# A change to a kernel

A Trainium2 kernel in raw Bass. Each change is traced through the code before it is run; then its result is given, and at the end why.

## The inputs

From the reference program:

~~~python
D_MODEL = 1024
BATCH = 1
SEQ = 1024
DEPTH = 1
CHUNK = 64
EPS = 1e-6
SB_HEADS = 8
SB_HEAD_DIM = 64
SB_WIDTH = SB_HEADS * SB_HEAD_DIM
SB_BLOCK = 128
DN_HEADS = 4
DN_HEAD_DIM = 128
DN_WIDTH = DN_HEADS * DN_HEAD_DIM
CONV_WIDTH = 4
DN_CHUNK = CHUNK
ADA_SCALE = 0.3
IN_SIZES = [SB_WIDTH] * 4 + [DN_WIDTH] * 4 + [DN_HEADS] * 2 + [D_MODEL] * 2
IN_COLS = sum(IN_SIZES)
IN_SPLITS = [int(s) for s in np.cumsum(IN_SIZES)[:-1]]
kernel_name = "hybrid_stickbreak_gated_deltanet_block"
_drawn_inputs = setup_inputs
def setup_inputs(seed: int = 0) -> dict:
    key = jax.random.key(seed)
    ks = jax.random.split(key, 16)
    f32 = jnp.float32
    D = D_MODEL
    nrm = lambda k, shape, s: jax.random.normal(k, shape, f32) * s
    dt = jnp.exp(jax.random.uniform(ks[10], (DEPTH, DN_HEADS), f32, math.log(1e-3), math.log(1e-1)))
    return {
        "x": nrm(ks[0], (BATCH, SEQ, D), 1.0),
        "c": nrm(ks[1], (BATCH, D), 1.0),
        "ada_w": nrm(ks[2], (DEPTH, D, 3 * D), ADA_SCALE * D ** -0.5),
        "ada_b": nrm(ks[3], (DEPTH, 3 * D), 0.02),
        "norm_g": 1.0 + nrm(ks[4], (DEPTH, D), 0.02),
        "w_in": nrm(ks[5], (DEPTH, D, IN_COLS), D ** -0.5),
        "sb_q_g": 1.0 + nrm(ks[6], (DEPTH, SB_HEAD_DIM), 0.02),
        "sb_k_g": 1.0 + nrm(ks[7], (DEPTH, SB_HEAD_DIM), 0.02),
        "conv_w": nrm(ks[8], (DEPTH, CONV_WIDTH, 3 * DN_WIDTH), CONV_WIDTH ** -0.5),
        "dn_a_log": jnp.log(jax.random.uniform(ks[9], (DEPTH, DN_HEADS), f32, 1.0, 16.0)),
        "dn_dt_bias": dt + jnp.log(-jnp.expm1(-dt)),
        "dn_norm_g": 1.0 + nrm(ks[11], (DEPTH, DN_HEAD_DIM), 0.02),
        "w_branch_sb": nrm(ks[12], (DEPTH, SB_WIDTH, D), SB_WIDTH ** -0.5),
        "w_branch_dn": nrm(ks[13], (DEPTH, DN_WIDTH, D), DN_WIDTH ** -0.5),
        "w_out": nrm(ks[14], (DEPTH, D, D), D ** -0.5),
    }
def setup_inputs(seed=0):
    import zlib
    import numpy as np
    out = dict(_drawn_inputs(seed))
    spreads = {}
    factors = {'ada_b': 6.337,
     'norm_g': 8.0,
     'sb_q_g': 8.0,
     'sb_k_g': 8.0,
     'dn_a_log': 6.049,
     'dn_dt_bias': 2.745,
     'dn_norm_g': 8.0}
    for name, (base, spread) in spreads.items():
        noise = np.random.default_rng([zlib.crc32(name.encode()), seed]).standard_normal(out[name].shape)
        drawn = base * np.exp(spread * noise) if base else spread * noise
        out[name] = __import__('jax').numpy.asarray(drawn.astype(out[name].dtype))
    for name, factor in factors.items():
        out[name] = (out[name] * factor).astype(out[name].dtype)
    return out
~~~

## The kernel

This version passes the check below. Parts that the changes do not touch are left out, as marked.

~~~python
from contextlib import ExitStack
import numpy as np
import concourse.bass as bass
from concourse import mybir
F32 = mybir.dt.float32
F32R = mybir.dt.float32r
ALU = mybir.AluOpType
ACT = mybir.ActivationFunctionType
X = mybir.AxisListType.X
P = 128
EPS = 1e-6
MASKED = -(2.0 ** 100)
EXP_MAX = 40.0
KB = 1024
def constants():
    a = np.arange(P)
    row, col = a[:, None], a[None, :]
    blocks = [
        row == col,
        np.ones((P, P)),
        row >= col,
        row < col,
        np.where(row > col, 0.0, MASKED),
        np.where(row <= col, 0.0, MASKED),
        row <= col,
        row > col,
    ]
    return np.concatenate([np.asarray(x, np.float32) for x in blocks], axis=1)
def hybrid_block(nc, x, c, ada_w, ada_b, norm_g, w_in, sb_q_g, sb_k_g, conv_w, dn_a_log, dn_dt_bias,
                 dn_norm_g, w_branch_sb, w_branch_dn, w_out, const, out, upto=99):
    _, S, D = x.shape
    ST, KT = S // P, D // P
    SBW, DNW = w_branch_sb.shape[1], w_branch_dn.shape[1]
    HD = sb_q_g.shape[1]
    SBH = SBW // HD
    DND = dn_norm_g.shape[1]
    DNH = DNW // DND
    TAPS = conv_w.shape[1]
    assert (S, D, HD, DND, TAPS) == (1024, 1024, 64, 128, 4) and SBW == DNW == 512
    PAIRS = SBH // 2
    CT = 3 * DNW // P
    ZT = SBW // P
    COL_SBZ = 3 * SBW
    COL_DN = 4 * SBW
    COL_DNZ = COL_DN + 3 * DNW
    COL_BA = COL_DNZ + DNW
    COL_MSB = COL_BA + 2 * DNH
    COL_MDN = COL_MSB + D
    ctx = ExitStack()
    with ctx:
        base = (nc.sbuf_base + 31) // 32 * 32
        size = (nc.sbuf_usable_end - base) // 32 * 32
        ctx.enter_context(nc.sbuf_tensor("arena", [P, size // 4], F32))
        class Region:
            def __init__(self, start, end):
                self.at, self.end = start, end
            def __call__(self, name, shape, dt=F32):
                t = nc.alloc_sbuf_tensor_at(name, shape, dt, offset=base + self.at)
                self.at += (int(np.prod(shape[1:])) * 4 + 31) // 32 * 32
                assert self.at <= self.end, (name, self.at, self.end)
                return t
        def sem(name):
            return ctx.enter_context(nc.semaphore(name))
        psum = ctx.enter_context(nc.psum_tensor("psum", [P, 8, 512], F32))
        def bank(i):
            return psum[:, i, :]
        kept = Region(0, 72 * KB)
        hhi = kept("hhi", [P, KT, S], F32R)
        hturn = Region(kept.at, kept.end)("hturn", [P, KT, S])
        hlo = kept("hlo", [P, KT, S], F32R)
        ident = kept("ident", [P, P])
        ones = kept("ones", [P, P])
        identr = kept("identr", [P, P], F32R)
        gate = kept("gate", [P, D])
        paramT = kept("paramT", [P, 89])
        V_C, V_NG, V_AB, V_CW, V_DG = 0, KT, 2 * KT, 5 * KT, 5 * KT + TAPS * CT
        ba = kept("ba", [P, ST, 2 * DNH])
        alog = kept("alog", [P, DNH])
        dtb = kept("dtb", [P, DNH])
        silu_c = kept("silu_c", [P, KT])
        eps_ap = kept("eps_ap", [P, 1])
        R0 = kept.at
        REND = size
        WB = 2 * DNH
        r = Region(R0, REND)
        rows = r("rows", [P, 3, ST, SBW])
        over_rows = Region(R0, r.at)
        xrow = over_rows("xrow", [P, ST, D])
        ada = Region(R0 + 24 * KB, R0 + 48 * KB)("ada", [P, 3, KT, 2, P])
        w1raw = r("w1raw", [P, 2, KT, 256 + WB])
        w1 = r("w1", [P, 2, 2, KT, 256 + WB], F32R)
        w1hi, w1lo = w1[:, 0], w1[:, 1]
        over_h = Region(r.at, r.at + 16 * KB)
# ... lines 94 to 100 stand in the diff
        gacc = r("gacc", [P, D])
        sq1 = r("sq1", [P, 2, SBW])
        adab = r("adab", [33, D])
        params = r("params", [89, P])
        small = lambda name, n, dt=F32: r(name, [P, n], dt)
        ss0, y0, rstd0 = small("ss0", ST), small("y0", ST), small("rstd0", ST)
        nt0 = r("nt0", [P, 2, ST // 2])
        g1, shift, ab1 = small("g1", KT), small("shift", KT), small("ab1", KT)
        ec = r("ec", [P, 2, KT])
        gain = r("gain", [P, 3, HD])
        ss1, y1 = small("ss1", ST * SBH), small("y1", ST * SBH)
        nt1 = r("nt1", [P, 2, ST * SBH])
        rstd1 = r("rstd1", [P, ST, SBH])
        r = Region(R0 + 48 * KB, R0 + 96 * KB)
        qk = r("qk", [P, 2, 3, 2, S], F32R)
        vsh = [Region(R0 + (73 + 8 * i) * KB, R0 + (81 + 8 * i) * KB)(f"vsh{i}", [P, ST, 256]) for i in range(2)]
        vE = Region(R0 + 90 * KB, R0 + 92 * KB)("vE", [ST, SBW])
        r = Region(R0 + 96 * KB, R0 + 116 * KB)
        w3raw = r("w3raw", [P, KT, P])
        w3hl = r("w3hl", [P, 2, 2, KT, P], F32R)
        w3hi, w3lo = w3hl[:, :, 0], w3hl[:, :, 1]
        rowsr = Region(R0, R0 + 48 * KB)("rowsr", [P, 3, ST, SBW], F32R)
        w3x = [rowsr[:, i, :, P:2 * P] for i in range(2)]
        zst2 = rows[:, 0, 0:4, 0:P]
        NC, NW = 4, 6
        r = Region(R0 + 108 * KB, REND)
        stick = r("stick", [P, NC, S])
        wTs = r("wTs", [P, NW - 3, 4, P])
        wT_slots = [wTs[:, i] for i in range(NW - 3)] + [rows[:, 0, 4:8, 0:P], rows[:, 1, 0:4, 0:P], rows[:, 1, 4:8, 0:P]]
        ost = r("ost", [P, 2, P])
        vTe = r("vTe", [P, PAIRS, ST])
        floor = r("floor", [P, S])
        r = Region(R0, R0 + 96 * KB)
        dnT = r("dnT", [P, CT, S])
        xpad = r("xpad", [P, 2, TAPS - 1 + S])
        cacc = r("cacc", [P, 2, S])
        low = Region(R0 + 48 * KB, R0 + 96 * KB)
        high = Region(R0 + 116 * KB, REND)
        W4 = [P, DNH, P]
        NB = ST * DNH
        zst = high("zst", [P, 2, 512])
        inv = low("inv", [P, NB, P])
        AT = low("AT", [P, ST] + W4[1:])
        X32 = low("X32", [P, NB, 32])
        T32 = low("T32", [P, NB, 32])
        bias4 = low("bias4", [P, 512], F32R)
        state = low("state", W4)
        uld = Region(low.at, low.end)("uld", [P, 2] + W4[1:], F32R)
        X64 = low("X64", [64, 2 * DNH, 64])
        T64 = low("T64", [P, 2 * DNH, 64])
        blocks = Region(high.at, high.end)("blocks", [P, 2, 32, 32])
        unused = Region(high.at, high.end)("unused", [P, 2] + W4[1:])
        rhs = high("rhs", W4)
        xs = high("xs", W4)
        xr = high("xr", W4)
        qs4 = high("qs4", W4)
        outer = Region(high.at, high.end)("outer", [P, 240])
        kr = high("kr", [P, 2] + W4[1:])
        c4raw = high("c4raw", [P, 3, P])
        small4 = lambda name, n: high(name, [P, n, ST, DNH])
        ss4, y4, rn4 = small4("ss4", 2), small4("y4", 2), small4("rn4", 2)
        nt4 = [small4(f"nt4{i}", 2) for i in range(2)]
        dec4 = small4("dec4", 3)
        c4 = small4("c4", 5)
        sso, yo, fo = small4("sso", 1), small4("yo", 1), small4("fo", 1)
        beta = high("beta", [P, ST, DNH])
        ldec = high("ldec", [P, ST, DNH])
        ldec_hi = high("ldec_hi", [P, ST, DNH], F32R)
        ldec_lo = high("ldec_lo", [P, ST, DNH])
        after = high("after", [P, P], F32R)
        tmpa = high("tmpa", [P, 2, ST, DNH])
        expa = high("expa", [P, DNH])
        r = Region(R0 + 16 * KB, R0 + 80 * KB)
        ohi = r("ohi", [P, 2 * ZT, S], F32R)
        olo = r("olo", [P, 2 * ZT, S], F32R)
        r = Region(R0 + 16 * KB, R0 + 80 * KB)
        oraw = r("oraw", [P, 2 * ZT, S])
        zraw = r("zraw", [P, 2 * ZT, S])
        sg = Region(R0 + 80 * KB, R0 + 96 * KB)("sg", [P, 2, 2, S])
        w7hi = [Region(R0, R0 + 16 * KB)("w7hi0", [P, KT, 512], F32R),
# ... lines 181 to 194 left out
        act_chain, dve_chain = sem("act_chain"), sem("dve_chain")
        chained = {}
        def link(eng, chain, ins):
            chained[chain.name] = chained.get(chain.name, 0) + 1
            ins.then_inc(chain, 1)
            eng.wait_ge(chain, chained[chain.name])
# ... lines 201 to 203 left out
        def newton(dve, total, scale, eps, y, tmp, outp, factor=1.0):
            a, b = tmp
            link(dve, dve_chain, nc.vector.tensor_scalar(a, total, scale, eps, ALU.mult, ALU.add))
            link(dve, dve_chain, nc.vector.tensor_tensor(b, y, y, ALU.mult))
            link(dve, dve_chain, nc.vector.tensor_tensor(a, a, b, ALU.mult))
            link(dve, dve_chain, nc.vector.tensor_scalar(a, a, -0.5 * factor, 1.5 * factor, ALU.mult, ALU.add))
# ... lines 210 to 223 left out
        mod_first, mod_part, mod_mm, mod_ok, hf_ok = (sem(n) for n in ("mod_first", "mod_part", "mod_mm", "mod_ok", "hf_ok"))
# ... lines 225 to 230 left out
        gate_part, gacc_ok, gate_mm = sem("gate_part"), sem("gacc_ok"), sem("gate_mm")
        ss1_ok, y1_ok, n1_ok = sem("ss1_ok"), sem("y1_ok"), sem("n1_ok")
        join_ok = sem("join_ok")
        const_v = const.rearrange("p (n q) -> p n q", q=P)
        w_v = w_in[0].rearrange("(t p) n -> p t n", p=P)
        ada_v = ada_w[0].rearrange("(t p) n -> p t n", p=P)
        x_v = x[0].rearrange("(t p) d -> p t d", p=P)
        out_v = out[0].rearrange("(t p) d -> p t d", p=P)
        NCH = 3 * SBW // 256
        FIRST = ST - 1
        WARM = 40
        def ada_of(kt):
            return ada_2[:] if kt % 3 == 2 else ada[:, (kt + 1) % 3]
        def have_ada(eng, kt):
            eng.wait_ge(ada_in[kt % 3], 32 * (kt // 3 + 1))
        def sp_0(sp):
            def load_x(i):
                sp.dma_start(xrow[:, 2 * i:2 * i + 2, :], x_v[:, 2 * i:2 * i + 2, :]).then_inc(x_in[i], 16)
            load_x(0)
            sp.dma_start(ident[:], const_v[:, 0]).then_inc(const_in, 16)
            sp.dma_start(ones[:], const_v[:, 1]).then_inc(const_in, 16)
            for row0, n, src in (
                (V_C, KT, c[0].rearrange("(t p) -> t p", p=P)),
                (V_NG, KT, norm_g[0].rearrange("(t p) -> t p", p=P)),
                (V_AB, 3 * KT, ada_b[0].rearrange("(t p) -> t p", p=P)),
                (V_CW, TAPS * CT, conv_w[0].rearrange("k (t p) -> (k t) p", p=P)),
                (V_DG, 1, dn_norm_g),
            ):
                sp.dma_start(params[row0:row0 + n, :], src).then_inc(par_in, 16)
            for i in range(1, ST // 2):
                load_x(i)
            def load_ada(kt):
                if kt == 3:
                    sp.wait_ge(mod_mm, 1)
                elif kt >= 4:
                    sp.wait_ge(mod_part, kt - 3)
                for part in range(2):
                    n0 = D * part + P * kt
                    sp.dma_start(ada_of(kt)[:, :, part], ada_v[:, :, n0:n0 + P]).then_inc(ada_in[kt % 3], 16)
            def load_tiles(a, b, done):
                for ch in range(2):
                    sp.dma_start(w1raw[:, ch, a:b, 0:256], w_v[:, a:b, 256 * ch:256 * ch + 256]).then_inc(done, 16)
            load_ada(0)
            sp.wait_ge(par_ok, 1)
            load_tiles(0, 2, const_in)
            load_ada(1)
            load_ada(2)
            load_tiles(2, 4, w1_in[0])
            load_ada(3)
            load_tiles(4, KT, w1_in[1])
            for kt in range(4, KT):
                load_ada(kt)
            load_w1(sp, 2)
            load_w1(sp, 3)
        def load_w1(sp, ch):
            sp.wait_ge(w1_lo, max(ch - 1, 2))
            sp.dma_start(w1raw[:, ch % 2, :, 0:256], w_v[:, :, 256 * ch:256 * ch + 256]).then_inc(w1_in[ch % 2], 16)
            if ch == NCH - 1:
                sp.dma_start(w1raw[:, ch % 2, :, 256:256 + WB], w_v[:, :, COL_BA:COL_BA + WB]).then_inc(w1_in[ch % 2], 16)
        def turned(half, kt):
            return bank((KT * half + kt) % FIRST)
        def pe_0(pe):
            pe.wait_ge(const_in, 32)
            pe.wait_ge(par_in, 80)
            nc.tensor.transpose(bank(7)[:, 0:89], params[:, :], ident[0:89, 0:89]).then_inc(par_t, 1)
            for _ in range(WARM):
                nc.tensor.transpose(turned(0, FIRST - 1)[:, 0:P], ident[:, :], ident[:, :])
            pe.wait_ge(par_ok, 1)
            for half in range(2):
                if half:
                    modulation(pe, 0)
                for kt in range(KT):
                    for i in range(ST // 2):
                        st = ST // 2 * half + i
                        if kt == 0:
                            pe.wait_ge(xn_ok, st + 1)
                        if i == 0 and KT * half + kt >= FIRST:
                            pe.wait_ge(xt_ok, KT * half + kt - FIRST + 1)
                        t = nc.tensor.transpose(turned(half, kt)[:, P * i:P * i + P], xrow[:, st, P * kt:P * kt + P], ident[:, :])
                    t.then_inc(xt_mm, 1)
# ... lines 311 to 316 stand in the diff
            if kt == 0:
                pe.wait_ge(ec_ok, 2)
                have_ada(pe, kt)
                for part in range(2):
                    for k in range(KT):
                        t = nc.tensor.matmul(mod_cols(part, SAME), ada_of(kt)[:, k, part],
                                             silu_c[:, k:k + 1].to_broadcast([P, SAME]), start=k == 0, stop=k == KT - 1)
                t.then_inc(mod_mm, 1)
# ... lines 325 to 332 stand in the diff
            def norm(half):
                a, b = ST // 2 * half, ST // 2 * (half + 1)
                for st in range(a, b):
                    act.wait_ge(x_in[st // 2], 16)
                    if st >= 2:
                        act.wait_ge(sqx_ok, st - 1)
                    nc.scalar.activation(hst[:, st % 2], xrow[:, st, :], ACT.Square,
                                         accum_out=ss0[:, st:st + 1]).then_inc(sqx_ok, 1)
                    if st == 1:
                        act.wait_ge(par_ok, 1)
                        nc.scalar.activation(ec[:, 0], paramT[:, V_C:V_C + KT], ACT.Exp, scale=-1.0).then_inc(ec_ok, 1)
                act.wait_ge(sqx_ok, b)
                link(act, act_chain, nc.scalar.activation(y0[:, a:b], ss0[:, a:b], ACT.Ln, bias=eps_ap[:, 0:1],
                                                          scale=1.0 / D))
                nc.scalar.activation(y0[:, a:b], y0[:, a:b], ACT.Exp, scale=-0.5).then_inc(y_ok, 1)
            def keep_turned(half, kt):
                act.wait_ge(xt_mm, KT * half + kt + 1)
                nc.scalar.copy(hturn[:, kt, 512 * half:512 * half + 512], turned(half, kt)).then_inc(xt_ok, 1)
            def high_w(q):
                act.wait_ge((const_in, w1_in[0], w1_in[1], w1_in[1])[q], 32 if q else 64)
                kts = slice(2 * q, 2 * q + 2)
                nc.scalar.copy(w1hi[:, :, kts, 0:256], w1raw[:, :, kts, 0:256]).then_inc(w1q_hi if q < 2 else w1_hi, 1)
            def first_sum(kt):
# ... lines 356 to 363 stand in the diff
                                     bias=paramT[:, V_AB + kt:V_AB + kt + 1])
                nc.scalar.activation(g1[:, kt:kt + 1], mod_cols(1), ACT.Identity, bias=ab1[:, kt:kt + 1],
                                     scale=paramT[:, V_NG + kt:V_NG + kt + 1]).then_inc(mod_ok, 1)
                act.wait_ge(mod_ok, kt + 1)
                act.wait_ge(xt_ok, KT + kt + 1)
                if kt >= 2:
                    act.wait_ge(hlo_ok, kt - 1)
                for h in (hst[:, kt % 2], hhi[:, kt]):
                    t = nc.scalar.activation(h, hturn[:, kt], ACT.Identity, bias=shift[:, kt:kt + 1],
                                             scale=g1[:, kt:kt + 1])
                t.then_inc(hf_ok, 1)
            norm(0)
            norm(1)
            for kt in range(KT):
                keep_turned(0, kt)
            high_w(0)
            keep_turned(1, 0)
            modulate(0)
            for kt in range(1, KT):
                keep_turned(1, kt)
            for kt in range(1, KT):
                modulate(kt)
                if kt + 2 < KT:
                    first_sum(kt + 2)
                if kt < 4:
                    high_w(kt)
        sqx_ok, xt_ok = sem("sqx_ok"), sem("xt_ok")
        def scale_rows(dve, half):
            a, b = ST // 2 * half, ST // 2 * (half + 1)
            dve.wait_ge(y_ok, half + 1)
            link(dve, dve_chain, newton(dve, ss0[:, a:b], 1.0 / D, EPS, y0[:, a:b], (nt0[:, 0], nt0[:, 1]),
                                        rstd0[:, a:b]))
            for st in range(a, b):
                nc.vector.tensor_scalar(xrow[:, st, :], xrow[:, st, :], rstd0[:, st:st + 1], None,
                                        ALU.mult).then_inc(xn_ok, 1)
        def dve_0(dve):
            def channel_sums(kt):
# ... lines 401 to 407 stand in the diff
            def low_w(q):
                dve.wait_ge(w1q_hi if q < 2 else w1_hi, q % 2 + 1)
                kts = slice(2 * q, 2 * q + 2)
                nc.vector.tensor_tensor(w1lo[:, :, kts, 0:256], w1raw[:, :, kts, 0:256], cast(w1hi[:, :, kts, 0:256]),
                                        ALU.subtract).then_inc(w1q_lo if q < 2 else w1_lo, 1)
            dve.wait_ge(const_in, 32)
            nc.vector.memset(eps_ap[:], EPS)
            nc.vector.tensor_copy(identr[:], ident[:])
            dve.wait_ge(par_t, 1)
            nc.vector.tensor_copy(paramT[:], bank(7)[:, 0:89]).then_inc(par_ok, 1)
            nc.vector.memset(no_value, 0.0)
            dve.wait_ge(ec_ok, 1)
            link(dve, dve_chain, nc.vector.tensor_scalar(ec[:, 0], ec[:, 0], 1.0, None, ALU.add))
            link(dve, dve_chain, nc.vector.reciprocal(ec[:, 1], ec[:, 0]))
            nc.vector.tensor_tensor(silu_c[:], paramT[:, V_C:V_C + KT], ec[:, 1], ALU.mult).then_inc(ec_ok, 1)
            dve.wait_ge(ec_ok, 2)
            nc.vector.scalar_tensor_tensor(out=ab1[:], in0=paramT[:, V_AB + KT:V_AB + 2 * KT], scalar=1.0,
                                           in1=paramT[:, V_NG:V_NG + KT], op0=ALU.add, op1=ALU.mult)
            scale_rows(dve, 0)
            scale_rows(dve, 1)
            low_w(0)
            channel_sums(1)
            for kt in range(KT):
                low_h(kt)
                if kt % 2 and kt < KT - 1:
                    low_w(kt // 2 + 1)
                if kt + 2 < KT:
                    channel_sums(kt + 2)
        def weighted_sum(dve, acc, weights, done, begun=False):
            if not begun:
                link(dve, dve_chain, nc.vector.tensor_scalar(acc, weights[:, 0], silu_c[:, 0:1], None, ALU.mult))
            for kt in range(1, KT):
                t = nc.vector.scalar_tensor_tensor(out=acc, in0=weights[:, kt], scalar=silu_c[:, kt:kt + 1],
                                                   in1=acc, op0=ALU.mult, op1=ALU.add)
                if kt < KT - 1:
                    link(dve, dve_chain, t)
            t.then_inc(done, 1)
        def width_1(ch):
            return 256 + WB if ch == NCH - 1 else 256
        def high_of(ch):
            return w1hi2 if ch == 2 else w1hi[:, ch % 2 if ch < 2 else (ch + 1) % 2 if ch < NCH - 1 else 0]
        def low_of(ch):
            return w1lo2 if ch == 2 else w1lo[:, ch % 2 if ch < 2 else (ch + 1) % 2 if ch < NCH - 1 else 0]
        def both_of(ch):
            return w12[:] if ch == 2 else w1[:, :, (ch + 1) % 2, :, 0:256]
        def slot_free(eng, ch):
            if ch == 2:
                eng.wait_ge(hlo_ok, KT)
            else:
                eng.wait_ge(r_mm, ST if ch < NCH - 1 else 3 * ST)
        def high_1(dve, ch):
            dve.wait_ge(w1_in[ch % 2], 32 + 16 * (ch // 2 + (ch == NCH - 1)))
            slot_free(dve, ch)
            n = width_1(ch)
            nc.vector.tensor_copy(high_of(ch)[:, :, 0:n], w1raw[:, ch % 2, :, 0:n]).then_inc(w1_hi, 1)
        def low_1(pool, ch):
            pool.wait_ge(w1_hi, ch + 1)
            slot_free(pool, ch)
            n = width_1(ch)
            nc.gpsimd.tensor_tensor(low_of(ch)[:, :, 0:n], w1raw[:, ch % 2, :, 0:n], cast(high_of(ch)[:, :, 0:n]),
                                    ALU.subtract).then_inc(w1_lo, 1)
        def low_2(dve):
            dve.wait_ge(w1_hi, 3)
            nc.vector.tensor_tensor(w1lo2, w1raw[:, 0, :, 0:256], cast(w1hi2), ALU.subtract).then_inc(w1_lo, 1)
        def pool_0(pool):
            pass
        GG = D // P
        no_value = adab[32:33, 0:SBW]
        vd_out = sem("a_vd_out")
        v_in = [sem(f"a_v_in{i}") for i in range(2)]
        def sp_1(sp):
            sp.dma_start(gain[:, 0], sb_q_g.to_broadcast([P, HD])).then_inc(par1_in, 16)
            sp.dma_start(gain[:, 1], sb_k_g.to_broadcast([P, HD])).then_inc(par1_in, 16)
            sp.dma_start(alog[:], dn_a_log.to_broadcast([P, DNH])).then_inc(par1_in, 16)
            sp.dma_start(dtb[:], dn_dt_bias.to_broadcast([P, DNH])).then_inc(par1_in, 16)
            for g in range(GG):
                if g == 0:
                    sp.wait_ge(mod_part, 5)
                if g >= 2:
                    sp.wait_ge(gate_part, g - 1)
# ... lines 488 to 530 left out
        def gate_rows(pe):
            pe.wait_ge(r_ok, ST)
            pe.wait_ge(gacc_ok, 1)
            for half in range(2):
                t = nc.tensor.matmul(bank(5 + half), ones[:], gacc[:, 512 * half:512 * half + 512], start=True, stop=True)
# ... lines 536 to 557 left out
        def act_1(act):
# ... lines 559 to 562 left out
            for n in range(ST, (NCH - 1) * ST):
# ... lines 564 to 576 left out
                if n in (2 * ST + 7, 4 * ST + 1):
                    act.wait_ge(ss1_ok, 1 if n < 4 * ST else 2)
                    link(act, act_chain, nc.scalar.activation(y1[:], ss1[:], ACT.Ln, bias=eps_ap[:, 0:1], scale=1.0 / HD))
                    nc.scalar.activation(y1[:], y1[:], ACT.Exp, scale=-0.5).then_inc(y1_ok, 1)
                    if n >= 4 * ST:
                        act.preload_act_table_set("sigmoid_and_others")
        def dve_1(dve):
            def gate_sum(g):
                dve.wait_ge(adag_in[g % 2], 16 * (g // 2 + 1))
                weighted_sum(dve, gacc[:, P * g:P * g + P], adag[:, g % 2], gate_part)
            def squares(part):
                for st in range(ST):
                    t = nc.vector.tensor_tensor(sq1[:, st % 2], rows[:, part, st], rows[:, part, st], ALU.mult)
                    link(dve, dve_chain, t)
                    t = nc.vector.tensor_reduce(ss1[:, SBH * st:SBH * (st + 1)],
                                                sq1[:, st % 2].rearrange("p (h d) -> p h d", d=HD), X, ALU.add)
                t.then_inc(ss1_ok, 1)
            def normalize(part):
                dve.wait_ge(y1_ok, part + 1)
                link(dve, dve_chain, newton(dve, ss1[:], 1.0 / HD, EPS, y1[:], (nt1[:, 0], nt1[:, 1]),
                                            rstd1[:].rearrange("p s h -> p (s h)")))
                for st in range(ST):
                    v = rows[:, part, st].rearrange("p (h d) -> p h d", d=HD)
                    t = nc.vector.tensor_tensor(v, v, rstd1[:, st, :, None].to_broadcast([P, SBH, HD]), ALU.mult)
                    if part:
                        link(dve, dve_chain, t)
                        t = nc.vector.tensor_tensor(v, v, gain[:, 2, None, :].to_broadcast([P, SBH, HD]), ALU.mult)
                if part:
# ... lines 605 to 618 left out
            nc.vector.tensor_tensor(gacc[0:1, :], gacc[0:1, :], adab[0:1, :], ALU.add).then_inc(gacc_ok, 1)
# ... lines 620 to 628 left out
        def pool_1(pool):
            def join(ch):
                if ch > 2:
                    pool.wait_ge(join_ok, (ch - 2) * ST)
                for st in range(ST):
                    pool.wait_ge(r_ok, (ch - 1) * ST + st + 1)
                    both = rows[:, 1 if ch == 2 else 2, st]
                    nc.gpsimd.tensor_tensor(rows[:, ch // 2, st, 256 * (ch % 2):256 * (ch % 2) + 256],
                                            both[:, 0:256], both[:, 256:512], ALU.add).then_inc(join_ok, 1)
# ... lines 638 to 786 left out
        TURNS = ((1, 0), (1, 1), (0, 1), (0, 0))
# ... lines 788 to 803 left out
        def half_of(u):
            part, half = TURNS[u % 4]
            return u // 4 % 2, part, slice(512 * half, 512 * half + 512)
# ... lines 807 to 835 left out
        def pe_2(pe):
            def turn(u):
                part, half = TURNS[u % 4]
# ... lines 839 to 842 left out
                for j in range(4):
                    f = nc.tensor.transpose(turn_bank(u)[:, P * j:P * j + P],
                                            rows[:, part, 4 * half + j, P * (u // 4):P * (u // 4) + P], ident[:, :])
# ... lines 846 to 918 left out
        def act_2(act):
            def high(u):
                pp, part, cols = half_of(u)
# ... lines 922 to 924 left out
                for head in range(2):
                    t = nc.scalar.copy(qk[0:HD, pp, part, head, cols], turn_bank(u)[HD * head:HD * head + HD])
                t.then_inc(fh_ok, 1)
            def keep(n):
# ... lines 929 to 931 left out
                nc.scalar.activation(stick[:, n % NC, 0:keys(n)], z_cols(n), ACT.Sigmoid, scale=-1.0).then_inc(keep_ok, 1)
# ... lines 933 to 965 left out
        def dve_2(dve):
            def low(u):
                pp, part, cols = half_of(u)
                dve.wait_ge(fh_ok, u + 1)
                for head in range(2):
                    out_ = qk[0:HD, pp, 2, head, cols] if part else qk[HD:P, pp, 0, head, cols]
                    t = nc.vector.tensor_tensor(out_, turn_bank(u)[HD * head:HD * head + HD],
                                                cast(qk[0:HD, pp, part, head, cols]), ALU.subtract)
# ... lines 974 to 1018 left out
        def decays_exp(act):
            act.wait_ge(pre_a, 1)
            nc.scalar.activation(expa[:], alog[:], ACT.Exp)
            nc.scalar.activation(tmpa[:, 0], tmpa[:, 0], ACT.Exp, scale=-1.0)
            link(act, act_chain, nc.scalar.activation(ldec[:], ldec[:], ACT.Exp))
            nc.scalar.activation(ldec[:], ldec[:], ACT.Ln, bias=1.0).then_inc(pre_b, 1)
        def decays_in(dve):
            ch = lambda ins: link(dve, dve_chain, ins)
# ... lines 1027 to 1029 left out
            ch(nc.vector.tensor_tensor(t1, a_in, dtb[:, None, :].to_broadcast([P, ST, DNH]), ALU.add))
# ... lines 1031 to 1033 left out
            ch(nc.vector.tensor_scalar(t0, t0, 1.0, None, ALU.add))
# ... lines 1035 to 1041 left out
        def pe_3(pe):
# ... lines 1043 to 1051 left out
            for j, m in enumerate((c4raw[:, 1], c4raw[:, 2], ones[:])):
# ... lines 1053 to 1071 left out
        def dve_3(dve):
            nc.vector.memset(xpad[:, :, 0:TAPS - 1], 0.0).then_inc(tap_ok, 1)
            decays_in(dve)
            for i in range(CT):
# ... lines 1076 to 1082 left out
                acc = cacc[:, i % 2]
                tap = [paramT[:, V_CW + CT * k + i:V_CW + CT * k + i + 1] for k in range(TAPS)]
                nc.vector.tensor_scalar(acc, xpad[:, i % 2, 0:S], tap[0], None, ALU.mult).then_inc(tap_ok, 1)
                for k in range(1, TAPS):
                    dve.wait_ge(tap_ok, 1 + TAPS * i + k)
                    nc.vector.scalar_tensor_tensor(out=acc, in0=xpad[:, i % 2, k:k + S], scalar=tap[k], in1=acc,
                                                   op0=ALU.mult, op1=ALU.add).then_inc(tap_ok, 1)
# ... lines 1090 to 1100 left out
        def sp_4(sp):
# ... lines 1102 to 1114 left out
            def inverses_in():
                sp.wait_ge(g["iout"], 32)
                for b in range(4):
                    part = slice(32 * b, 32 * b + 32)
                    sp.dma_start(inv[part, :, part], i_dram[0, part].rearrange("n j i -> j n i")).then_inc(g["vin"], 16)
                    sp.dma_start(X32[part], i_dram[1, part].rearrange("n j i -> j n i")).then_inc(g["vin"], 16)
# ... lines 1121 to 1139 left out
        def pe_4(pe):
# ... lines 1141 to 1143 left out
            def back_to_rows(r):
# ... lines 1145 to 1148 left out
                for part in range(2):
                    for h in range(DNH):
                        t = nc.tensor.transpose(bank((6 if r % 2 else 0) + part)[:, P * h:P * h + P],
                                                dnT[:, DNH * part + h, P * r:P * r + P], ident[:, :])
# ... lines 1153 to 1325 left out
        def act_4(act):
# ... lines 1327 to 1329 left out
            def squares(r):
# ... lines 1331 to 1333 left out
                for part in range(2):
                    for h in range(DNH):
                        t = nc.scalar.activation(unused[:, part, h, :], bank((6 if r % 2 else 0) + part)[:, P * h:P * h + P],
                                                 ACT.Square, accum_out=ss4[:, part, r, h:h + 1])
                t.then_inc(g["sq"], 1)
            def rsqrt():
                act.wait_ge(g["sq"], ST)
                link(act, act_chain, nc.scalar.activation(y4[:], ss4[:], ACT.Ln, bias=eps_ap[:, 0:1]))
                nc.scalar.activation(y4[:], y4[:], ACT.Exp, scale=-0.5).then_inc(g["y"], 1)
# ... lines 1343 to 1366 left out
            def scaled_queries(r):
# ... lines 1368 to 1370 left out
                for h in range(DNH):
                    t = nc.scalar.activation(qs4[:, h, :], bank(1)[:, P * h:P * h + P], ACT.Copy,
                                             scale=dec4[:, 0, r, h:h + 1])
# ... lines 1374 to 1382 left out
            def rsqrt_out():
                act.wait_ge(g["oy"], 1)
                link(act, act_chain, nc.scalar.activation(yo[:], sso[:], ACT.Ln, bias=eps_ap[:, 0:1], scale=1.0 / DND))
                nc.scalar.activation(yo[:], yo[:], ACT.Exp, scale=-0.5).then_inc(g["oy"], 1)
# ... lines 1387 to 1438 left out
        def dve_4(dve):
            ch = lambda ins: link(dve, dve_chain, ins)
# ... lines 1441 to 1443 left out
            def norms():
# ... lines 1445 to 1453 left out
                nc.vector.scalar_tensor_tensor(out=c4[:, 4], in0=ss4[:, 1], scalar=EPS, in1=rn4[:, 1], op0=ALU.add, op1=ALU.mult)
# ... lines 1455 to 1470 left out
            def solve_blocks(k):
# ... lines 1472 to 1475 left out
                ch(nc.vector.tensor_tensor(blocks[:, 0, 0:k, k + 1:32], blocks[:, 0, 0:k, k + 1:32], new, ALU.add))
# ... lines 1477 to 1486 left out
            def right_side(r):
# ... lines 1488 to 1490 left out
                for h in range(DNH):
                    t = nc.vector.scalar_tensor_tensor(out=rhs[:, h, :], in0=bank(0)[:, P * h:P * h + P],
                                                       scalar=c4[:, 0, r, h:h + 1],
                                                       in1=dnT[:, 2 * DNH + h, P * r:P * r + P], op0=ALU.mult, op1=ALU.add)
# ... lines 1495 to 1501 left out
            def new_state(r):
                dve.wait_ge(g["SU"], r + 1)
                for h in range(DNH):
                    t = nc.vector.scalar_tensor_tensor(out=state[:, h, :], in0=state[:, h, :],
                                                       scalar=dec4[:, 2, r, h:h + 1], in1=bank(7)[:, P * h:P * h + P],
                                                       op0=ALU.mult, op1=ALU.add)
                t.then_inc(g["S"], 1)
            def output(r):
                dve.wait_ge(g["AV"], r + 1)
                dve.wait_ge(g["qe"], r + 1)
                nc.vector.tensor_tensor(dnT[:, 2 * DNH:CT, P * r:P * r + P], by_head(bank(0)), qs4[:], ALU.add
# ... lines 1513 to 1572 left out
        def pool_4(pool):
# ... lines 1574 to 1576 left out
            def log_decays(r):
                if r >= 1:
                    pool.wait_ge(g["D"], r)
                for m, part in enumerate((cast(ldec_hi[:, r]), ldec_lo[:, r])):
                    t = nc.gpsimd.tensor_tensor(uld[:, m], every(c4raw[:, 1]), along(part), ALU.mult)
# ... lines 1582 to 1724 left out
        def pool_6(pool):
# ... lines 1726 to 1729 left out
            for n in range(2 * KT):
# ... lines 1731 to 1735 left out
                nc.gpsimd.tensor_tensor(a, a, b, ALU.add).then_inc(yt_ok, 1)
# ... lines 1737 to 1776 left out
        def dve_7(dve):
            for n in range(2 * ST):
# ... lines 1779 to 1788 left out
                nc.vector.tensor_tensor(res[:, n % 4], res[:, n % 4], xres[:, n % 4], ALU.add).then_inc(res_ok, 1)
# ... lines 1790 to 1836 left out
~~~

## The check

Each version is built for the chip and then run in the instruction-level simulator with its race detector on. The run must end, and the outputs must be finite and agree with the reference within bounds. A version can fail by a data race, a semaphore race, a deadlock, NaN or inf, wrong values, a read of memory that it has not written, or a refusal by the build. The simulator fills memory that was never written with NaN and refuses most reads of bytes that still belong to an earlier tile.

## Change 1, to the kernel above

~~~diff
--- before.py
+++ after.py
@@ -94,7 +94,7 @@
         w12 = over_h("w12", [P, 2, KT, 256], F32R)
         w1hi2, w1lo2 = w12[:, 0], w12[:, 1]
         hst = r("hst", [P, 2, S])
-        macc = r("macc", [P, 2, 256])
+        macc = r("macc", [P, 2, 2, 256])
         r.at = over_h.at
         ada_2 = Region(r.at, r.at + 8 * KB)("ada_2", [P, KT, 2, P])
         adag = r("adag", [P, 2, KT, P])
@@ -311,6 +311,8 @@
         SAME = 64
         def mod_cols(part, n=1):
             return bank(7)[:, SAME * part:SAME * part + n]
+        def by_part(kt, e):
+            return macc[:, kt % 2, e].rearrange("p (a b) -> p a b", a=2)
         def modulation(pe, kt):
             if kt:
                 pe.wait_ge(mod_ok, kt)
@@ -325,8 +327,9 @@
                 return
             pe.wait_ge(mod_part, kt)
             for part in range(2):
-                t = nc.tensor.matmul(mod_cols(part), macc[:, kt % 2, P * part:P * part + P], ones[:, 0:1],
-                                     start=True, stop=True)
+                for e in range(2):
+                    t = nc.tensor.matmul(mod_cols(part), macc[:, kt % 2, e, P * part:P * part + P], ones[:, 0:1],
+                                         start=e == 0, stop=e == 1)
             t.then_inc(mod_mm, 1)
         def act_0(act):
             act.preload_act_table_set("natural_log_exp_and_others")
@@ -356,8 +359,9 @@
                 act.wait_ge(ec_ok, 2)
                 have_ada(act, kt)
                 act.wait_ge(mod_mm, kt - 1)
-                nc.scalar.activation(macc[:, kt % 2].rearrange("p (a b) -> p a b", a=2), ada_of(kt)[:, 0], ACT.Copy,
-                                     scale=silu_c[:, 0:1]).then_inc(mod_first, 1)
+                for e in range(2):
+                    t = nc.scalar.activation(by_part(kt, e), ada_of(kt)[:, e], ACT.Copy, scale=silu_c[:, e:e + 1])
+                t.then_inc(mod_first, 1)
             def modulate(kt):
                 act.wait_ge(mod_mm, kt + 1)
                 nc.scalar.activation(shift[:, kt:kt + 1], mod_cols(0), ACT.Identity,
@@ -401,7 +405,18 @@
                 have_ada(dve, kt)
                 if kt >= 3:
                     dve.wait_ge(mod_first, kt - 2)
-                weighted_sum(dve, macc[:, kt % 2].rearrange("p (a b) -> p a b", a=2), ada_of(kt), mod_part, kt >= 3)
+                for k in range(2 if kt >= 3 else 0, KT):
+                    acc, part, by = by_part(kt, k % 2), ada_of(kt)[:, k], silu_c[:, k:k + 1]
+                    if k < 2:
+                        t = nc.vector.tensor_scalar(acc, part, by, None, ALU.mult)
+                    else:
+                        if k >= (4 if kt >= 3 else 2):
+                            dve.wait_ge(dve_chain, chained["dve_chain"] - 1)
+                        t = nc.vector.scalar_tensor_tensor(out=acc, in0=part, scalar=by, in1=acc, op0=ALU.mult, op1=ALU.add)
+                    if k < KT - 2:
+                        t.then_inc(dve_chain, 1)
+                        chained["dve_chain"] += 1
+                t.then_inc(mod_part, 1)
             def low_h(kt):
                 dve.wait_ge(hf_ok, kt + 1)
                 nc.vector.tensor_tensor(hlo[:, kt], hst[:, kt % 2], cast(hhi[:, kt]), ALU.subtract).then_inc(hlo_ok, 1)
~~~

### Trace

1. Hunks in order.
 - `macc` grows from `[P, 2, 256]` to `[P, 2, 2, 256]`, 2 KB to 4 KB per partition.
 - `by_part(kt, e)` views one accumulator of slot `kt % 2` as `[P, 2, 128]`.
 - `modulation` for kt >= 1 issues two matmuls per part into `mod_cols(part)` in bank 7, an accumulation over e = 0, 1.
 - `first_sum` on ScalarE writes two products, k = 0 and k = 1, into the two accumulators; only the last increments `mod_first`.
 - `channel_sums` on VectorE replaces `weighted_sum` by a loop over k with two interleaved accumulators, hand-made `dve_chain` increments and waits at `chained - 1`, and `mod_part` on the last instruction.

2. Space. `over_h` covers 16 KB from `r.at`, and `r` starts at the same place: `hst` takes bytes 0 to 8 KB, `macc` now 8 to 12 KB. Then `r.at = over_h.at`, and since `w12` is 2*8*256*4 = 16 KB, `over_h.at` is the 16 KB mark. `ada_2` and `adag` therefore do not move, and 12 KB stays below them.

3. Does the larger `macc` meet `w1lo2`, at 8 to 16 KB, too early? `low_2` waits `w1_hi` 3, after `high_1(2)`, which waits `hlo_ok` at KT = 8. `hlo_ok` 8 follows `hf_ok` 8, which follows `mod_mm` 8, the last matmul that reads `macc`. The extra 2 KB is covered by that chain.

4. Matmuls. For part 0: e=0 has start, e=1 has stop; then part 1 likewise. The start for part 1 clears the written-bits of bank 7 in the quadrants, but part 0 is already complete and its data stays. The groups are sequential, not interleaved. Operands are fp32 `[P, 128]` and `ones[:, 0:1]`, as before. `pe.wait_ge(mod_ok, kt)` protects bank 7 from the ScalarE readers of the former kt. The sum of two accumulators gives the same total over the eight k.

5. ScalarE `first_sum(3)`: slot 1. It waits `mod_mm` at 2, that is, kt=0 and kt=1 done, so the matmuls that read slot 1 are finished. For kt=4 it waits 3, so kt=2 has left slot 0. For kt=7 it waits 6, so kt=5 has left slot 1. The view `ada_of(kt)[:, e]` is `[P, 2, 128]`, as is the output. Both writes are complete once the second's increment fires, since the ScalarE queue is strict FIFO and its instructions finish in turn. VectorE waits `mod_first` at kt-2 before k=2. This closes.

6. Reload of `ada` slots: `load_ada(6)` waits `mod_part` 3, the end of `channel_sums(3)`, which itself followed `mod_first` 1. Both readers of the slot are finished. `load_ada(4)` waits `mod_part` 1, and kt=1 had only VectorE reading it.

7. The VectorE chain, kt=1, with the count c at entry. Increments go to k < KT-2 = 6, so:
 - k=0 makes c+1, k=1 makes c+2, with no wait and different accumulators.
 - k=2 waits (c+2)-1 = c+1: k=0 complete, the right producer for accumulator 0. It makes c+3.
 - k=3 waits c+2: k=1 complete. It makes c+4.
 - k=4 waits c+3: k=2 complete. It makes c+5.
 - k=5 waits c+4: k=3 complete. It makes c+6.
 - k=6 waits c+5: k=4 complete. It does not increment, and `chained` stays at c+6.
 - k=7 again waits (c+6)-1 = c+5.

8. Question: does k=7 wait for its producer? `acc` for k=7 is `by_part(kt, 1)`, last written by k=5, whose completion makes the chain c+6. The wait at c+5 shows only that k=4 completed. It repeats the threshold k=6 already had, because k=6 added nothing to the count. The read by k=7 of accumulator 1, and its write to it, thus follow k=5's write with no semaphore.

9. Could something else order k=5 before k=7? Between them stands only k=6, which waits for k=4 and signals nothing. `mod_part` comes after k=7. No other wait is in the loop. The Trainium skill's VectorE page says the DRAIN does not make a same-engine read-after-write safe, and that a semaphore is the means. It also says that one intervening VectorE instruction removed the stale read in measurement; k=6 is such an instruction, so on silicon the value might well be right. The check, however, uses a race detector, and the printed kernel waits on every such dependency, as in `link` and `dve.wait_ge(tap_ok, 1 + TAPS * i + k)`. Order by queue alone is not completion order there.

10. Middle and last trips, kt=3 and kt=7: k starts at 2. With c at entry, k=2 makes c+1, k=3 c+2, k=4 waits c+1 and makes c+3, k=5 waits c+2 and makes c+4, k=6 waits c+3. k=7 waits c+3 too, whereas k=5 is c+4. The same gap appears for each kt from 1 to 7.

11. Could the bookkeeping hang? Each increment has its `chained` addition, so later `link` calls wait for reachable totals. `mod_part` still rises once per kt. k=6 has no increment of its own; its write is covered by the `mod_part` of k=7 on the assumption that VectorE, a strict FIFO engine, completes in order, which `squares` also relies on. No deadlock is visible. The key `"dve_chain"` is filled by earlier `link` calls if the semaphore's name is kept.

12. Weighing: space, matmul grouping, ScalarE handoff and counts hold. The one fault is k=7 against k=5 on `macc[:, kt % 2, 1]`, present on every schedule from `channel_sums(1)` on, with the threshold one short. The forecast is a data race reported on `macc`; the remaining chance lies in the detector accepting the intervening instruction as order.

Verdict before the run: it fails with a data race (chance of passing: 12 in 100).

### Result

The version failed with a data race.

~~~text
RaceCondition: Single-core race (core 0)
READ(macc_69) without proper synchronization with prior op WRITE(macc_69) which is DVE instruction #33, but this READ is only synchronized with DVE instructions through #32.
Prior Instruction I-7899 : DVE TensorScalarPtr wait:S[dve_chain]>=16 out=[dt.float32@macc_69_set+768:[[1024, 128], [1, 256]]] in=[dt.float32@ada_64_set+5376:[[6144, 128], [1, 256]], dt.float32@silu_c_60_set+5:[[8, 128], [1, 1]], dt.float32@macc_69_set+768:[[1024, 128], [1, 256]]] op0=AluOpType.mult reverse0=False op1=AluOpType.add reverse1=False apply_transpose=False is_tensor_scalar_addr=False is_scalar_tensor_tensor=True is_tensor_tensor_scan=False negate_second_output=False  update:S[dve_chain]++1
Current Instruction I-7903 : DVE TensorScalarPtr wait:S[dve_chain]>=17 out=[dt.float32@macc_69_set+768:[[1024, 128], [1, 256]]] in=[dt.float32@ada_64_set+5888:[[6144, 128], [1, 256]], dt.float32@silu_c_60_set+7:[[8, 128], [1, 1]], dt.float32@macc_69_set+768:[[1024, 128], [1, 256]]] op0=AluOpType.mult reverse0=False op1=AluOpType.add reverse1=False apply_transpose=False is_tensor_scalar_addr=False is_scalar_tensor_tensor=True is_tensor_tensor_scan=False negate_second_output=False  update:S[mod_part]++1
~~~

## Trying a fix

Steps 7 and 8 found it. For kt=1, c is 12: the prior instruction, DVE #33, is k=5 (`silu_c` +5), making `dve_chain` 18; the current one, k=7, waits 17. Counting k=6 too makes `chained - 1` reach 18, keeping one rule throughout the loop.

~~~diff
--- before.py
+++ after.py
@@ -414,5 +414,5 @@
                             dve.wait_ge(dve_chain, chained["dve_chain"] - 1)
                         t = nc.vector.scalar_tensor_tensor(out=acc, in0=part, scalar=by, in1=acc, op0=ALU.mult, op1=ALU.add)
-                    if k < KT - 2:
+                    if k < KT - 1:
                         t.then_inc(dve_chain, 1)
                         chained["dve_chain"] += 1
~~~

With k=6 counted, k=7 waits c+6 for kt=1 and 2 and c+4 for kt from 3 on, in each case the increment of k=5. The count from k=6 may still be pending at k=7, as that of k=1 is at k=2, and later `link` waits include it. No memory moves. The remaining risk is a second fault hidden by the first, perhaps in the two-matmul groups or the two-write ScalarE handoff, whose printed waits look sufficient. Chance of passing: 90 in 100.

The patched version passed the check.

The run confirms that counting k=6 gives k=7 a wait on k=5 that the detector accepts, and that the check finds no second fault behind it; the patched version was not run on a chip. The patch cures the fault with a real semaphore order and adds no wait. The two-accumulator interleave stays, as k=7 still need not wait for k=6. The wait line could instead have used the full count for k=7.

## Why change 1 failed

The rule is the race detector's, shown by the message: a VectorE read needs a wait or an explicit drain that covers the completion of its VectorE producer, and queue order with one instruction between does not count. Before the change, `weighted_sum` passed every instruction but the last through `link`, so each one waited for the full count of all before it.

On a chip, the Trainium skill's VectorE page denies that the DRAIN makes a same-engine read-after-write safe. It also reports that one intervening VectorE instruction removed the stale reads it measured, the tail of a tile among them. k=6 is such an instruction, so by that measurement only the checker objects. This kernel on a chip is not run.

The trace in hindsight. Steps 7 and 8 decided it and hold. Step 10's count for kt from 3 to 7 also holds: k=7 waits c+3, k=5 makes c+4.

The result settles step 9's doubt: the detector does not accept the intervening k=6 as order. The message's `S[dve_chain]` supports step 11's assumption about the semaphore's name. The patched version supports the remaining checks on `macc` space, the two-matmul accumulation and the ScalarE handoff, in the simulator only.

To carry over. When a same-engine chain is split into two interleaved accumulators with a wait at the count minus one, recount the last trips: an instruction that skips its increment leaves the next threshold one short of its producer.
